# A change to a kernel

A Trainium2 kernel in Tile. Each change is traced through the code before it is run; then its result is given, and at the end why.

## The inputs

From the reference program:

~~~python
D_MODEL = 1024
BATCH = 1
SEQ = 128
DEPTH = 2
DEC_BATCH = 1
DEC_SEQ = 512
PAST_LEN = 128
GRID_W = 64
N_DIRS = 2
D_A = D_MODEL // 4
RW_HEAD = 64
H_A = D_A // RW_HEAD
LORA_W = 64
LORA_A = 64
LORA_G = 128
D_B = D_MODEL // 2
DIFF_DH = 64
H_B = D_B // (2 * DIFF_DH)
D_C = D_MODEL // 4
HY_ORDER = 2
HY_DIRS = 2
HY_BANDS = 16
HY_EMB = 1 + 2 * HY_BANDS
HY_FFN = 64
HY_TARGET = 1e-2
HY_SHORT_PCT = 0.3
HY_LONG_PCT = 1.5
D_FF = 4 * D_MODEL
ROPE_BASE = 10000.0
Q_BLOCK = 128
RMS_EPS = 1e-6
GN_EPS = 64e-5
COL_SIZES = (3 * D_A, 2 * LORA_W, 2 * LORA_A, LORA_G, D_B, D_B, D_B, 3 * D_C)
IN_COLS = sum(COL_SIZES)
kernel_name = 'hybrid_rwkv7_diffattn_hyena_dit_step'
_first_inputs = setup_inputs
_narrow_inputs = setup_inputs
~~~

The reference program's inputs, by name, type and shape:

~~~text
x_prompt: float32 [1, 128, 1024]
x_sample: float32 [1, 512, 1024]
state_rwkv: float32 [1, 2, 2, 4, 64, 64]
cache_k: float32 [1, 2, 128, 4, 2, 64]
cache_v: float32 [1, 2, 128, 4, 128]
c: float32 [1, 1024]
c_ctx: float32 [1024]
w_mod: float32 [2, 1024, 6144]
b_mod: float32 [2, 6144]
g_mix_pre: float32 [2, 1024]
g_mix_post: float32 [2, 1024]
g_ffn_pre: float32 [2, 1024]
g_ffn_post: float32 [2, 1024]
w_in: float32 [2, 1024, 3456]
rwkv_conv: float32 [2, 3, 768]
rwkv_w0: float32 [2, 2, 256]
rwkv_w2: float32 [2, 2, 64, 256]
rwkv_a0: float32 [2, 2, 256]
rwkv_a2: float32 [2, 2, 64, 256]
rwkv_g2: float32 [2, 128, 256]
rwkv_kk: float32 [2, 256]
rwkv_ka: float32 [2, 256]
rwkv_rk: float32 [2, 4, 64]
rwkv_ln_w: float32 [2, 256]
rwkv_ln_b: float32 [2, 256]
diff_lq1: float32 [2, 64]
diff_lk1: float32 [2, 64]
diff_lq2: float32 [2, 64]
diff_lk2: float32 [2, 64]
diff_subln: float32 [2, 128]
hy_conv_w: float32 [2, 3, 768]
hy_conv_b: float32 [2, 768]
hy_w1: float32 [2, 33, 64]
hy_b1: float32 [2, 64]
hy_freq: float32 [2, 64]
hy_w2: float32 [2, 64, 64]
hy_b2: float32 [2, 64]
hy_w3: float32 [2, 64, 1024]
hy_decay: float32 [2, 256]
hy_bias: float32 [2, 2, 256]
w_out: float32 [2, 1024, 1024]
w_ff1: float32 [2, 1024, 4096]
w_ff2: float32 [2, 4096, 1024]
~~~

## The kernel

This version passes the check below. Parts that the changes do not touch are left out, as marked.

~~~python
import math
from contextlib import ExitStack
import numpy as np
import concourse.bass as bass
import concourse.tile as tile
from concourse import mybir
F32 = mybir.dt.float32
F32R = mybir.dt.float32r
F16 = mybir.dt.float16
AF = mybir.ActivationFunctionType
ALU = mybir.AluOpType
AX = mybir.AxisListType
PSUM = bass.MemoryType.PSUM
P = 128
# ... lines 15 to 17 left out
T = TL + TC
NT = T // P
D = 1024
KD = D // P
# ... lines 22 to 25 left out
V_GMP, V_GFP, V_RCONV, V_W0, V_A0, V_KK, V_KA, V_RK, V_LNW, V_LNB = 0, 8, 16, 34, 38, 42, 44, 46, 48, 50
# ... lines 27 to 34 left out
def _consts():
    c = {}
    f32 = np.float32
    c["ident"] = np.eye(P, dtype=f32)
    s, t = np.meshgrid(np.arange(P), np.arange(P), indexing="ij")
    gm = np.stack([np.stack([s < t, s <= t], 1), np.stack([s > t, s >= t], 1)])
    c["gmask"] = np.ascontiguousarray(gm.transpose(1, 0, 2, 3).reshape(P, 4 * P)).astype(f32)
    tt, ss = s, t
    cm = []
    for d in range(2):
        for i in range(7):
            b = 1 << i
            lo, hi = (ss // b, tt // b) if d == 0 else (tt // b, ss // b)
            cm.append((tt == ss) | ((hi % 2 == 1) & (lo == hi - 1)))
    c["cmask"] = np.stack(cm, 1).astype(f32).reshape(P, 14 * P)
    f = np.arange(P)
# ... lines 51 to 61 stand in the diff
    ar, ac = rows[:, None].astype(f32) * inv, cols[:, None].astype(f32) * inv
    ang = np.concatenate([ar, ar, ac, ac], 1).astype(np.float64).T
    sgn = np.where((np.arange(64) // 16) % 2 == 0, -1.0, 1.0)[:, None]
    cs = np.stack([np.tile(np.cos(ang), (2, 1)), np.tile(np.sin(ang) * sgn, (2, 1))], 1)
    c["rope"] = cs.astype(f32).reshape(P, 2 * TL)
    embs = []
    tn = []
    for L, order in ((TL, np.concatenate([np.arange(0, TL, 2), np.arange(1, TL, 2)])), (TC, np.arange(TC))):
        tl = np.linspace(0.0, 1.0, L, dtype=f32)[:, None]
        an = (f32(2.0 * math.pi / L) * np.arange(L, dtype=f32))[:, None]
        bands = np.linspace(1e-4, 15, 16, dtype=f32)[None]
        z = (bands * an).astype(f32).astype(np.float64)
        e = np.concatenate([tl, np.cos(z), -np.sin(z)], 1).astype(f32)
        embs.append(e[order])
        tn.append(-tl[order, 0])
    c["emb"] = np.ascontiguousarray(np.concatenate(embs, 0).T)
    c["tneg"] = np.ascontiguousarray(np.concatenate(tn).reshape(NT, P).T)
# ... lines 79 to 82 left out
    for par in range(2):
        for fn in (np.cos, np.sin):
            m = fn(n[par::2][:, None] * th[None])
            fw.append(m)
            iv.append(m.T)
    def pack(ms):
        out = []
        for m in ms:
            h, l = _hl(m)
            for q in (h, l):
                out.append(q.reshape(-1, P, q.shape[1]).transpose(1, 0, 2).reshape(P, -1))
        return np.ascontiguousarray(np.stack(out, 1).reshape(P, -1))
# ... lines 95 to 99 left out
class Net:
    def __init__(self, ctx, tc, I, O, dbg=None, nl=NL):
        self.ctx, self.tc, self.nc, self.I, self.O = ctx, tc, tc.nc, I, O
        self.dbg = dbg or {}
        self.nl = nl
        self.n = 0
        self.rr = self.nff = 0
    def psum(self, c, **kw):
        for nm, n in kw.items():
            self.n += 1
            setattr(self, nm, c.enter_context(self.tc.tile_pool(name=f"{nm}_{self.n}", bufs=n, space=PSUM,
                                                                reuse_waits="tile")))
    def sb(self, c, name, bufs, side=None):
        self.n += 1
        kw = {} if side is None else {"side": side}
        return c.enter_context(self.tc.tile_pool(name=f"{name}_{self.n}", bufs=bufs, reuse_waits="tile", **kw))
    def t(self, pool, shape, dt=F32, tag=None, nm=None, bufs=None):
        self.n += 1
        nm = nm or tag
        kw = {} if bufs is None else {"bufs": bufs}
        return pool.tile(shape, dt, name=f"{nm}_{self.n}", tag=tag, **kw)
# ... lines 121 to 142 left out
    def tr(self, out, in_):
        self.nc.tensor.transpose(out, in_, self.ident)
# ... lines 145 to 149 left out
    def hl_tiles(self, pool):
        if pool is None:
# ... lines 152 to 161 left out
    def col(self, i, n=1, p0=0, p1=P):
        return self.vec[p0:p1, i:i + n]
    def setup(self):
        nc, tc, ctx, I = self.nc, self.tc, self.ctx, self.I
        ep = lambda *a, **k: ctx.enter_context(tc.tile_pool(*a, **k))
        self.pc = ep(name="const", bufs=1)
        self.pl = ep(name="layer", bufs=2)
        self.pwr, self.pwh, self.pwl = ep(name="wr", bufs=3), ep(name="wh", bufs=2), ep(name="wl", bufs=2)
        self.pA = ep(name="A", bufs=8)
        self.b1 = ep(name="b1", bufs=2, space=PSUM, side="right")
        self.pd = ep(name="dram", bufs=1, space=bass.MemoryType.DRAM)
        pc = self.pc
        def cload(name, shape, dt=F32):
            x = self.t(pc, shape, dt, name)
            (nc.sync if dt == F32 else nc.gpsimd).dma_start(x, I["k_" + name])
            return x
        cc = self.t(pc, [P, KD, 2], F32, "cc")
        nc.sync.dma_start(cc, I["cT"])
        self.sc = self.t(pc, [P, KD, 32], F32, "sc")
        nc.vector.memset(self.sc, 0.0)
        nc.scalar.activation(self.sc[:, :, 0:2], cc, AF.Silu)
# ... lines 183 to 193 stand in the diff
        self.hsum = cload("hsum", [P, 2])
# ... lines 195 to 208 stand in the diff
        pr = self.t(pl, [P, 2, 64], F32, "dpr", bufs=1)
        nc.vector.tensor_tensor(out=pr, in0=dv[:, 0::2], in1=dv[:, 1::2], op=ALU.mult)
        s = self.t(pl, [P, 2], F32, "dsum")
        nc.vector.tensor_reduce(out=s, in_=pr, axis=AX.X, op=ALU.add)
        e = self.t(pl, [P, 2], F32, "dexp")
        nc.scalar.activation(e, s, AF.Exp)
        nlam = self.t(pl, [P, 1], F32, "nlam")
        nc.vector.scalar_tensor_tensor(out=nlam, in0=e[:, 1:2], scalar=-lam0, in1=e[:, 0:1],
                                       op0=ALU.add, op1=ALU.subtract)
        slw = self.t(pl, [P, 1], F32, "slw")
        nc.vector.tensor_scalar(out=slw, in0=vec[:, V_SUBLN:V_SUBLN + 1], scalar1=(1.0 - lam0) * math.sqrt(128.0),
                                scalar2=None, op0=ALU.mult)
        omka = self.t(pl, [P, 2], F32, "omka")
        nc.vector.tensor_scalar(out=omka, in0=vec[:, V_KA:V_KA + 2], scalar1=-0.5, scalar2=1.0,
                                op0=ALU.mult, op1=ALU.add)
        hb = self.t(pl, [P, 8], F32, "hb")
        nc.vector.tensor_scalar(out=hb, in0=vec[:, V_W0:V_W0 + 8], scalar1=0.5, scalar2=None, op0=ALU.mult)
# ... lines 226 to 233 stand in the diff
                i = 2 * k + hf
                if l + g > 0 or 8 <= i < 11:
                    w = self.t(self.pwr, [P, 2, 512], F32, "wr")
                elif 11 <= i < 15:
                    w = self.t((self.pwh, self.pwl)[i % 2], [P, 2, 512], F32, ("wh", "wl")[i % 2])
# ... lines 239 to 253 stand in the diff
            nc.gpsimd.memset(gp, 1.0)
            for j in ((0, 1) if g == 1 else (2, 3)):
                nc.sync.dma_start(gp[32 * j:32 * j + 2], I["gpost"][l, g - 1, j % 2])
            nc.vector.tensor_tensor(out=rows, in0=rows, in1=gp, op=ALU.mult)
# ... lines 258 to 279 stand in the diff
        for a, j in enumerate(js):
            self.nc.sync.dma_start(d[:, a * 512:a * 512 + 512], rows[32 * j:32 * j + 2])
        return d
    def mod_gate(self, d, pool):
        out = []
        for c in range(2):
            g = self.t(pool, [P, 1024], F32, f"gate{c}", bufs=1)
            self.nc.sync.dma_start(g, d[c:c + 1].partition_broadcast(P))
            out.append(g.rearrange("p (a b) -> p a b", a=2))
        return out
# ... lines 290 to 306 stand in the diff
        if l + 1 < self.nl:
            yield from self.mods(l + 1, pool)
    def rstd(self, pool, ss, n, eps, shape, nm="rstd"):
# ... lines 310 to 316 stand in the diff
        ps = self.pb2("psA")
        def mm(k, i, a, b, hf):
            self.nc.tensor.matmul(ps[:, hf, :320], (h, l)[a][:, k * P:(k + 1) * P],
                                  act[b][k][:, hf * 320:hf * 320 + 320],
                                  start=k == 0 and i == 0, stop=k == KD - 1 and i == 2)
        parts = ((0, 0, 0), (1, 0, 1), (2, 1, 0))
        if apart:
            for hf in range(2):
                for k in range(KD):
                    for p in parts:
                        mm(k, *p, hf)
        else:
            for k in range(KD):
                for p in parts:
                    for hf in range(2):
                        mm(k, *p, hf)
        return ps[:, :, :320]
    def denseB(self, pss, srcs, act, order=None, need=None):
        n = len(srcs)
        order = order or range(n)
        for q, i in enumerate(order):
# ... lines 338 to 348 left out
    def five(self):
        return [self.pc1("psB") for _ in range(NT)]
# ... lines 351 to 362 left out
    def ff_split(self, w, x, nm, px):
# ... lines 364 to 366 left out
        for i, n in enumerate(nm):
# ... lines 368 to 386 left out
        ps = self.pc1("psF")[:, :320]
# ... lines 388 to 390 left out
    def ff_plain(self, sa, sb, px, A, tmp, f):
# ... lines 392 to 405 left out
        f += [self.t(tmp, [P, 2, T], F32R, "f") for _ in range(2)]
        self.ff_square(r, [(x[:, 0], x[:, 1]) for x in f])
        yield
    def ff_square(self, r, out):
        for i, (h, l) in enumerate(out):
# ... lines 411 to 413 left out
    def ff_pair(self, w, A, tmp, out):
# ... lines 415 to 417 left out
        add = lambda o, a, b, e=nc.vector, op=ALU.add: e.tensor_tensor(out=o, in0=a, in1=b, op=op)
        nc.scalar.copy(c12, self.ff_prod(w["B11"], A["A11"]))
        add(c11, c12, self.ff_prod(w["B21"], A["A12"]))
        nc.scalar.copy(c22, self.ff_prod(w["T1"], A["S1"]))
        add(c12, c12, self.ff_prod(w["T2"], A["S2"]))
# ... lines 423 to 428 left out
    def ff_first(self, ys):
        A = {"A11": [], "A12": []}
        for y in ys:
            x = self.t(self.pA, [P, 2, 2, 320], F32R, "A", "ffA")
            self.split(x[:, 0], x[:, 1], y[:, :, :320], "a", "v")
            for b in range(2):
                A[("A11", "A12")[b]].append((x[:, 0, b], x[:, 1, b]))
        return A
    def ff_rest(self, ys, A, pool, tmp):
        nc = self.nc
        v, g = nc.vector, nc.gpsimd
        tt = lambda e, o, a, b, op=ALU.subtract: e.tensor_tensor(out=o, in0=a, in1=b, op=op)
        tl = lambda pl, tg: self.t(pl, [P, 2, 2, 320], F32R, tg, "ffS")
        for n in ("A21", "A22", "S1", "S2", "S3", "S4"):
            A[n] = []
        t2s = []
        for i, y in enumerate(ys):
            if i % 2 == 0:
                t0 = tl(tmp, "f")
            x, t2 = t0[:, :, i % 2], tl(pool, "Ax")
            t2s.append(t2)
            self.split(x[:, 0], x[:, 1], y[:, 0, 320:], "a", "v")
# ... lines 451 to 457 stand in the diff
                t3 = tl(pool, "Ax")
            s = self.t(tmp, [P, 4, 320], F32, "f", "ffs")
            a11, a21, a12, a22 = y[:, 0, :320], y[:, 0, 320:], y[:, 1, :320], y[:, 1, 320:]
            tt(v, s[:, 0], a21, a22, ALU.add)
            tt(v, s[:, 1], s[:, 0], a11)
            tt(g, s[:, 2], a11, a21)
            tt(g, s[:, 3], a12, s[:, 1])
            self.split(t1[:, 0], t1[:, 1], s[:, :2], "a", "v")
            self.split(t2[:, 0, 1], t2[:, 1, 1], s[:, 2], "a", "v")
# ... lines 467 to 473 stand in the diff
        if bias is None:
            nc.scalar.activation(out, u, AF.Copy, scale=wc)
        else:
            nc.scalar.activation(out, u, AF.Identity, scale=wc, bias=bias)
        for a, b in ((0, TL), (TL, T)):
            nc.vector.scalar_tensor_tensor(out=out[:, a + 1:b], in0=u[:, a:b - 1], scalar=wm, in1=out[:, a + 1:b],
                                           op0=ALU.mult, op1=ALU.add)
            nc.vector.scalar_tensor_tensor(out=out[:, a:b - 1], in0=u[:, a + 1:b], scalar=wp, in1=out[:, a:b - 1],
                                           op0=ALU.mult, op1=ALU.add)
    def h2(self, x):
        return x.rearrange("p (h n) -> p h n", h=2)
    def mm640(self, lhsT, rhs, parts=P):
        ps = self.phz("ps640")
        pairs = lhsT if isinstance(lhsT, list) else [(lhsT, rhs)]
        for hf in range(2):
            for i, (a, b) in enumerate(pairs):
# ... lines 490 to 492 left out
    def headscale(self, pool, sq, n, eps, fn):
        nc = self.nc
        ps = self.pb1("pshs")
# ... lines 496 to 499 left out
        r = self.t(pool, [P, 2 * NT], F32, "hsr")
        nc.gpsimd.tensor_tensor(out=r, in0=m, in1=self.mhalf.to_broadcast([P, 2 * NT]), op=ALU.pow)
        rb = sq
        nc.vector.tensor_copy(rb.rearrange("p (j f) -> p j f", f=64), r.unsqueeze(2).to_broadcast([P, 2 * NT, 64]))
        yield
        for a, b in ((0, 384), (384, T)):
            ps = self.pb1("pshb")
            for j in range(a, b, P):
                self.tr(ps[:, j - a:j - a + P], rb[:, j:j + P])
            fn(slice(a, b), ps[:, :b - a])
            yield
    def attention(self, l, pool, head, fill):
        units = []
        stages = (self.at_scores, self.at_values, self.at_out)
        todo = [(h, j) for h in range(4) for j in range(NT)]
        nxt = head
# ... lines 516 to 522 stand in the diff
                if j == 2 and h < 3:
                    nxt = self.at_head(l, h + 1)
                units.append({"j": j, "h": h, "head": head})
            for k, f in enumerate(stages):
                if 0 <= n - k < len(todo):
                    f(units[n - k], pool)
            if n >= 16:
                next(fill, None)
        for _ in fill:
            pass
    def at_tile(self, nm):
        return self.t(self.pA, [P, 2, T], F32, "A", nm)
    def at_head(self, l, h):
        nc, I = self.nc, self.I
        rot = [(i + 16) % 32 for i in range(32)]
        kr = self.at_tile("kr").rearrange("p a t -> p (a t)")
# ... lines 539 to 565 left out
    def at_scores(self, u, pool):
# ... lines 567 to 571 left out
        for m in range(2):
# ... lines 573 to 583 left out
            pm.append(pe)
# ... lines 585 to 593 left out
    def at_values(self, u, pool):
        nc, w, nk, j = self.nc, u["w"], u["nk"], u["j"]
        wt = self.t(self.pwr, [P, 1024], F32, "wr", "awt")[:, :T]
        for i0 in range(0, nk, TL):
            w_ = min(TL, nk - i0)
            pst = self.pb1("pst")
            for i in range(w_ // P):
                self.tr(pst[:, i * P:(i + 1) * P], w[:, i0 + i * P:i0 + (i + 1) * P])
# ... lines 602 to 608 left out
    def at_out(self, u, pool):
# ... lines 610 to 616 left out
        nc.gpsimd.tensor_tensor(out=r, in0=sm, in1=self.mhalf, op=ALU.pow)
        nc.gpsimd.tensor_scalar(out=on, in0=o, scalar1=r, scalar2=None, op0=ALU.mult)
        psy = self.t(self.pst, [P, 512], F32, "pst", "psy")[:, :P]
        self.tr(psy, on)
# ... lines 621 to 636 left out
    def weave(*gens, back=None):
        gens = list(gens)
        while gens:
            for g in list(gens):
                try:
                    next(g)
                except StopIteration:
                    gens.remove(g)
            if back is not None:
                next(back, None)
    @staticmethod
    def mesh(*gens):
        gens = list(gens)
        while gens:
            for g in list(gens):
                try:
                    next(g)
# ... lines 654 to 660 left out
    def rw_operands(self, l, ur, pool, tmp):
        nc, I = self.nc, self.I
# ... lines 663 to 679 left out
        self.rw = [{"ug": ug, "g2": g2} for _ in range(2)]
# ... lines 681 to 699 left out
        def tail(p):
            w = self.rw[p]
            toks = [pair("tok") for _ in range(2)]
            for d, tok in enumerate(toks):
# ... lines 704 to 715 left out
    def rw_begin(self, pool, pG):
# ... lines 717 to 726 left out
        self.inv = [self.rw_inverse(G, pG, pool, i) for i, G in enumerate(self.gs[0] + self.gs[1])]
        for g in self.inv[:2]:
            for _ in range(2):
                next(g)
                yield
    def rw_scan(self, l, pool, pG, fin, back):
# ... lines 733 to 743 left out
        def inv_at(g, tick):
            for _ in range(tick):
# ... lines 746 to 771 left out
        actors += [inv_at(g, max(4 * i - 2, 0)) for i, g in enumerate(self.inv)]
        self.weave(*actors, finish_when(0), finish_when(1), back=back)
        for _ in back:
            pass
    def each640(self, pairs, fn):
        for hf in range(2):
            sl = slice(hf * 320, hf * 320 + 320)
            ps = self.pb1("ps640")[:, :320]
            for i, (a, b) in enumerate(pairs):
# ... lines 781 to 783 left out
    def rw_prep(self, l, p, d, w, tw, ua, w2, a2, smask, S, pair, pool, psm):
        nc, I = self.nc, self.I
# ... lines 786 to 809 left out
        nc.vector.tensor_tensor(out=v5(L), in0=v5(L), in1=lm.unsqueeze(2).to_broadcast([P, NT, P]), op=ALU.subtract)
# ... lines 811 to 847 left out
    def tokmajor(self, out, src):
        for a, b in ((0, 384), (384, T)):
            ps = self.pb1("pstr")
            for j in range(a, b, P):
                self.tr(ps[:, j - a:j - a + P], src[:, j:j + P])
# ... lines 853 to 856 left out
    def rw_inverse(self, G, pG, pool, ci):
# ... lines 858 to 870 left out
        for i, (s, j) in enumerate(ent):
# ... lines 872 to 875 left out
            gm = self.gmask[:, s["d"]].rearrange("p (a t) -> p a t", a=2).unsqueeze(1).to_broadcast([P, 2, 2, P])
# ... lines 877 to 886 left out
        nc.gpsimd.tensor_tensor(out=m16.rearrange("p (i e) t -> p i e t", i=2), in0=gb[:, :, :, 0],
                                in1=self.ident.unsqueeze(1).unsqueeze(1).to_broadcast([P, 2, 2, P]), op=ALU.add)
        if mixed:
            vw = lambda x: x.rearrange("p (i e) t -> p i e t", i=2)
            cm = lambda i, f=0: self.cmask[:, ::-1 if f else 1, i].unsqueeze(2).to_broadcast([P, 2, 2, P])
        else:
            vw = lambda x: x
            cm = lambda i, f=0: self.cmask[:, d ^ f, i].unsqueeze(1).to_broadcast([P, 4, P])
        ps = self.bank4(self.px, "px")
# ... lines 896 to 919 left out
        ps = self.bank4(self.px, "px")
# ... lines 921 to 924 left out
        ps = self.bank4(self.px, "px")
# ... lines 926 to 980 left out
                nc.tensor.matmul(py[es], SA[:, es], gb[:, i, e, 1], start=False, stop=True)
            if j in done:
                nc.vector.tensor_tensor(out=yacc[:, j], in0=yacc[:, j], in1=py, op=ALU.add)
            else:
                nc.scalar.copy(yacc[:, j], py)
                done.add(j)
            if lat:
                s["cur"] = 1 - s["cur"]
            yield
    def sinp(self, pool, out, x, shape):
        nc = self.nc
        q = self.t(pool, shape, F32, "hs", "hq")
        nc.vector.tensor_scalar(out=q, in0=x, scalar1=1.0 / (2.0 * math.pi), scalar2=MAGIC, op0=ALU.mult, op1=ALU.add)
        nc.vector.tensor_scalar(out=q, in0=q, scalar1=-MAGIC, scalar2=None, op0=ALU.add)
        nc.vector.scalar_tensor_tensor(out=x, in0=q, scalar=-TWO_PI_HI, in1=x, op0=ALU.mult, op1=ALU.add)
# ... lines 996 to 1019 stand in the diff
                nc.vector.tensor_scalar(out=self.h2(a), in0=ps, scalar1=vec[:64, b:b + 1],
                                        scalar2=vec[:64, V_FREQ:V_FREQ + 1], op0=ALU.add, op1=ALU.mult)
                h = self.t(tp, [P, T], F32, "hh", bufs=3)
                self.sinp(tp, h[:64], a, [64, T])
                if i == 0:
                    h = h[:64]
# ... lines 1026 to 1032 stand in the diff
            for i in range(NT):
# ... lines 1034 to 1040 stand in the diff
        m = self.t(tp, [P, 8], F32, "hnm")
        for o in range(2):
            fts = []
            acc = None
            for i in range(NT):
                ps = self.pb1("psh")
                nc.tensor.matmul(ps, f["h"][:, i * P:(i + 1) * P], f["w3"][:, o * 512:o * 512 + 512],
                                 start=True, stop=True)
                ft = self.t(tp, [P, 2, 256], F32, "hft", bufs=6)
                nc.vector.tensor_tensor(out=ft, in0=ps.rearrange("p (d c) -> p d c", d=2),
                                        in1=f["dc"][i].unsqueeze(1).to_broadcast([P, 2, 256]), op=ALU.mult)
                if i in (0, 4):
                    nc.vector.memset(ft[0:1, 1], 0.0)
                fts.append(ft)
                sq = self.t(tp, [P, 2, 256], F32, "hsq")
                nc.scalar.activation(sq, ft, AF.Square)
# ... lines 1057 to 1061 left out
                if i in (3, 4):
                    psn = self.pb1("psn")
                    for ct in range(2):
                        for dd in range(2):
                            nc.tensor.matmul(psn[:, ct:ct + 1], acc[:, dd, ct * P:(ct + 1) * P], self.ones,
# ... lines 1067 to 1069 left out
            for cs, op in enumerate((ALU.add, ALU.subtract)):
                spl = []
                for i, ft in enumerate(fts):
                    s = self.t(tp, [P, 256], F32, "hpm")
                    nc.vector.tensor_tensor(out=s, in0=ft[:, 0], in1=ft[:, 1], op=op)
                    hh = self.t(tp, [P, 256], F32R, "hph", bufs=10)
                    hl = self.t(tp, [P, 256], F32R, "hpl", bufs=10)
                    self.split(hh, hl, s, "a", "v" if i % 2 else "g")
                    spl.append((hh, hl))
                F = self.t(tp, [P, 2, 512], F32, "hF", bufs=1)
# ... lines 1080 to 1086 left out
                od = self.t(tp, [P, 512], F32, "hod", bufs=1)
# ... lines 1088 to 1096 left out
                g = self.t(tp, [P, 256], F32, "hG")
                nc.scalar.copy(g, ps[:, :256])
                nc.sync.dma_start(self.Fd[l][o, cs, :, 1024:], g)
        nc.gpsimd.tensor_tensor(out=nrm, in0=m, in1=self.mhalf.to_broadcast([P, 8]), op=ALU.pow)
        nc.gpsimd.tensor_scalar(out=nrm[:, :4], in0=nrm[:, :4], scalar1=1.0 / 512, scalar2=None, op0=ALU.mult)
        nc.gpsimd.tensor_scalar(out=nrm[:, 4:], in0=nrm[:, 4:], scalar1=1.0 / 128, scalar2=None, op0=ALU.mult)
    def cload(self, pool, shape, src, tag, bufs):
        x = self.t(pool, shape, F32R, tag, bufs=bufs)
        self.nc.gpsimd.dma_start(x, src)
        return x
    def hyena_consts(self, pool):
        f = [self.cload(pool, [P, 1024], self.I["k_dftf"][:, i * 1024:(i + 1) * 1024], f"dftf{i}", 1) for i in range(4)]
        f = [x.rearrange("p (q k c) -> p q k c", q=2, k=2) for x in f]
        self.dftf = {(par, cs): f[2 * par + cs] for par in range(2) for cs in range(2)}
        c = self.cload(pool, [P, 1024], self.I["k_dftc"], "dftc", 1)
        self.dftc = c.rearrange("p (s q c) -> p s q c", s=4, q=2)
    def dft_piece(self, pool, src, par, cs):
        i = par * 2 + cs
        x = self.cload(pool, [P, 1024], self.I[src][:, i * 1024:(i + 1) * 1024], "dft", 4)
        return x.rearrange("p (q k c) -> p q k c", q=2, k=2)
    def long_conv(self, l, o, z, gate, pool, last=False):
# ... lines 1118 to 1122 left out
        for cs in range(2):
            f = self.t(pool, [P, 1280], F32, "F", bufs=3)
            nc.sync.dma_start(f, self.Fd[l][o, cs])
            F.append(f)
        zs = []
        for a, b in ((0, 2), (2, 4), (4, 5)):
            ps = c2(self.pb1("psz"))
            for i in range(a, b):
                for ct in range(2):
# ... lines 1132 to 1136 left out
                    self.tr(ps[:, i - a, ct * P:(ct + 1) * P], src)
# ... lines 1138 to 1143 left out
        for cs in range(2):
# ... lines 1145 to 1159 left out
            Z.append((zf, zm))
        ps = self.pb1("psz")
# ... lines 1162 to 1165 left out
        def cmul(zr, zi, fr, fi, w):
            t1, t2, t3 = (c2(H(F32, "cm"))[:, :w] for _ in range(3))
# ... lines 1168 to 1176 left out
        yc = cmul(zc[:, 0:1], zc[:, 1:2], F[0][:, 1024:].unsqueeze(1), F[1][:, 1024:].unsqueeze(1), 1)
# ... lines 1178 to 1187 left out
        for y in yc:
            h, lo = c2(H(F32R, "ch"))[:, :1], c2(H(F32R, "cl"))[:, :1]
            self.split(h, lo, y, "a", "g")
            cf.append((h[:, 0], lo[:, 0]))
        im = {(par, cs): self.dft_piece(pool, "k_dfti", par, cs) for par in range(2) for cs in range(2)}
        outs = []
        for ct in range(2):
# ... lines 1195 to 1216 left out
            outs.append(y)
        return outs
    def hyena(self, l, x, pool):
        c = self.cload(pool, [P, 1024], self.I["k_dftc"], "dftc", 1)
# ... lines 1221 to 1239 left out
    def norm_tok(self, x, out, pool, junk=None):
        nc = self.nc
        ss = self.t(pool, [P, 1], F32, "ss")
        nc.scalar.activation(out if junk is None else junk, x, AF.Square, accum_out=ss)
        r = self.rstd(pool, ss, D, 1e-6, [P, 1])
        nc.vector.tensor_scalar(out=out, in0=x, scalar1=r, scalar2=None, op0=ALU.mult)
    def act_tiles(self):
        x = [self.t(self.pA, [P, 2, T], F32R, "A", f"act{k}") for k in range(KD)]
        return [y[:, 0] for y in x], [y[:, 1] for y in x]
    def norm_raw(self, xn, j0, j1, G, S, ys):
        nc = self.nc
        a, b = j0 * P, j1 * P
        for i in range(4):
            for q in range(2):
                k = i + 4 * q
                y = ys[i][:, q]
                ps = self.pb1("pstr")
                for j in range(j0, j1):
                    self.tr(ps[:, j * P - a:j * P - a + P], xn[j][:, k * P:(k + 1) * P])
# ... lines 1259 to 1265 left out
    def norm_feat(self, xn, j0, j1, G, S, act, pool, two=False):
# ... lines 1267 to 1269 left out
        for k in range(KD):
            ps = self.pb2("pstr")[:, 0] if two else self.pb1("pstr")
            for j in range(j0, j1):
                self.tr(ps[:, j * P - a:j * P - a + P], xn[j][:, k * P:(k + 1) * P])
            y = self.t(pool, [P, 384], F32, "hT") if two else self.t(pool, [P, 2, T], F32, "ym", "hT")[:, 0]
            m = min(b, TL) - a
            nc.scalar.activation(y[:, :m], ps[:, :m], AF.Identity, scale=G[:, k, 0:1], bias=S[:, k, 0:1])
            if b > TL:
                nc.vector.tensor_scalar(out=y[:, m:w], in0=ps[:, m:w], scalar1=G[:, k, 1:2], scalar2=S[:, k, 1:2],
                                        op0=ALU.mult, op1=ALU.add)
            self.split(act[0][k][:, a:b], act[1][k][:, a:b], y[:, :w], "a" if k % 2 else "v", "g" if k % 4 == 0 else "v")
    def prologue(self, xsrc, setup):
        nc = self.nc
        with ExitStack() as c:
            self.psum(c, b2=2, hz=1)
            ph = self.sb(c, "hf", 2, "right")
# ... lines 1286 to 1297 stand in the diff
                x = self.t(px, [P, D], F32, "xl")
# ... lines 1299 to 1308 stand in the diff
    def column(self, l, i, act, out, apart=False, scale=1.0):
        ps = self.denseA(self.I["w_in"][l, i], act, apart)
        self.nc.scalar.activation(self.h2(out), ps, AF.Copy, scale=scale)
        if "u" in self.dbg:
            self.nc.sync.dma_start(self.dbg["u"][i], out)
    def hyena_rwkv_columns(self, l, act, pR, ph, stack):
        hx = []
        for i in range(6):
            u = self.t(ph, [P, T], F32, "uhr", bufs=2)
            self.column(l, 17 + i, act, u, i < 2)
            x = self.t(ph, [P, T], F32, f"hx{i}")
            self.conv(u, V_HCONV + i, 6, x, bias=self.col(V_HCB + i))
            hx.append(x)
        self.hyena(l, hx, self.sb(stack, "hy", 1))
        ur = [None] * 9
        for i in (6, 7, 8, 0, 2, 4, 1, 3, 5):
            x = self.t(pR, [P, T], F32, "S", f"u{i}")
            if i < 6:
                u = self.t(ph, [P, T], F32, "uhr", bufs=2)
# ... lines 1328 to 1334 left out
        nc, I, O = self.nc, self.I, self.O
# ... lines 1336 to 1355 left out
    def layer(self, l, act, xsrc, xdst):
        nc, tc, I, O = self.nc, self.tc, self.I, self.O
        self.vec = self.vecs[l]
        last = l == self.nl - 1
        self.nlam, self.slw, self.omka, self.hb, self.hka = self.sm[l]
        dram = lambda nm, shape: self.t(self.pd, shape, F32, f"{nm}{l}")
        self.Yd = [dram(f"mix{i}_", [P, T]) for i in range(KD)]
        self.Qd = [dram(f"qk{i}_", [P, T]) for i in range(8)]
# ... lines 1364 to 1369 left out
        with ExitStack() as c1:
# ... lines 1371 to 1377 left out
            for _ in self.rw_operands(l, ur, (pk, prw), (ptmp, psm)):
                pass
            head0 = self.qkv_columns(l, act, ptmp)
        cR.close()
        prs, prg = self.sb(c, "rs", 2, "right"), self.sb(c, "rg", 2, "right")
# ... lines 1383 to 1389 left out
        d1, S2, G2, d2 = late
        with ExitStack() as c0:
# ... lines 1392 to 1396 left out
            with ExitStack() as c:
# ... lines 1398 to 1401 left out
                mix = [[None] * KD, [None] * KD]
# ... lines 1403 to 1408 left out
                for j, ps in self.dense_apart(ws, mix):
# ... lines 1410 to 1413 left out
                    if "x1" in self.dbg:
                        nc.sync.dma_start(self.dbg["x1"][j], x)
                    self.norm_tok(x, acc[j], pm)
                    if j == 2:
                        ys = [self.t(self.pA, [P, 2, T], F32, "A", "yr") if i < 2 else
                              self.t(pm, [P, 2, T], F32, "ym", "yr") for i in range(4)]
                        self.norm_raw(acc, 0, 3, G2, S2, ys)
                        A = self.ff_first(ys)
            cx = ExitStack()
            pax = self.sb(cx, "Ax", 6, "right")
            pf = self.sb(c0, "f", 8)
            wsrc = lambda p: (I["w_ff1"][l, 2 * p], I["w_ff1"][l, 2 * p + 1])
            fresh = lambda: [self.t(pf, [P, 2, T], F32R, "f") for _ in range(2)]
            parts = lambda fs: [(x[:, 0], x[:, 1]) for x in fs]
            for ch in range(4):
                f = []
# ... lines 1430 to 1447 stand in the diff
                    w = self.ff_load(wsrc(q)[0], pwx)
                    self.ff_load_rest(w, wsrc(q)[1], pwx)
                    self.ff_pair(w, A, pm, parts(f[p]))
                fs = [x for y in f for x in y]
                fh, fl = [x[:, 0] for x in fs], [x[:, 1] for x in fs]
                if ch == 3:
                    cx.close()
                    px = self.sb(c0, "x", 2, "right")
                    gate = self.mod_gate(d2, px)
                for hf in range(2):
                    src = [I["w_ff2"][l, ch, hf, i] for i in range(4)]
                    hs = slice(hf * 512, hf * 512 + 512)
                    if ch < 3 or hf == 0:
                        pss = self.five()
                        self.denseB(pss, src, (fh, fl))
# ... lines 1463 to 1469 left out
            ws = [self.load_w(x, pwx if i < 2 else px) for i, x in enumerate(src)]
            for j, ps in self.dense_apart(ws, (fh, fl)):
# ... lines 1472 to 1477 left out
                if not last:
                    self.norm_tok(x, acc[j], pm)
                    if j == 2:
                        self.norm_feat(acc, 0, 3, self.G1, self.S1, act, pm)
            if not last:
                self.norm_feat(acc, 3, 5, self.G1, self.S1, act, pm)
        return act
    def run(self):
        setup = self.setup()
        next(setup)
        x0 = self.I["x"]
        xs = [x0] + [self.t(self.pd, [NT, P, D], F32, f"x2_{l}") for l in range(self.nl - 1)] + [self.O["y"]]
        self.Fd = [self.t(self.pd, [2, 2, P, 1280], F32, f"spec{l}") for l in range(self.nl)]
        act = self.prologue(x0, setup)
        for l in range(self.nl):
            act = self.layer(l, act, xs[l], xs[l + 1])
_COLS_A = list(range(1152, 2176)) + list(range(0, 1152)) + list(range(2688, 3456))
def _arrays(inp):
    A = np.ascontiguousarray
    g = {k: np.asarray(v) for k, v in inp.items()}
    r = {}
    r["x"] = A(np.concatenate([g["x_sample"][0], g["x_prompt"][0]], 0).reshape(NT, P, D))
    r["cT"] = A(np.stack([g["c"][0], g["c_ctx"]], 1).reshape(KD, P, 2).transpose(1, 0, 2))
    wi = g["w_in"][:, :, _COLS_A].reshape(NL, KD, P, 23, P)
    r["w_in"] = A(wi.transpose(0, 3, 2, 1, 4)).reshape(NL, 23, P, KD * P)
    r["w_v"] = A(g["w_in"][:, :, 2176:2688].reshape(NL, 4, 2, P, 512).transpose(0, 1, 3, 2, 4)).reshape(NL, 4, P, 1024)
    r["w_out"] = A(g["w_out"].reshape(NL, 4, 2, P, 2, 512).transpose(0, 4, 1, 3, 2, 5)).reshape(NL, 2, 4, P, 1024)
    r["w_ff1"] = A(g["w_ff1"].reshape(NL, KD, P, 32, P).transpose(0, 3, 2, 1, 4)).reshape(NL, 32, P, 1024)
    r["w_ff2"] = A(g["w_ff2"].reshape(NL, 4, 4, 2, P, 2, 512).transpose(0, 1, 5, 2, 4, 3, 6)).reshape(
        NL, 4, 2, 4, P, 1024)
    wm = g["w_mod"].reshape(NL, KD, P, 3, 2, 2, 512)
    r["w_mod"] = A(wm.transpose(0, 3, 1, 4, 2, 5, 6)).reshape(NL, 3, KD, 2, P, 2, 512)
    r["bmod"] = A(np.repeat(g["b_mod"].reshape(NL, 3, 4, 1, 512), 2, 3))
    gp = np.stack([g["g_mix_post"], g["g_ffn_post"]], 1).reshape(NL, 2, 2, 1, 512)
    r["gpost"] = A(np.repeat(gp, 2, 3))
    def cols(x):
        return x.reshape(NL, -1, P).transpose(0, 2, 1)
    def pad(x):
        return np.concatenate([x, np.zeros_like(x)], 1)[:, :, None]
    vec = np.concatenate([
        cols(g["g_mix_pre"]), cols(g["g_ffn_pre"]), cols(g["rwkv_conv"]), cols(g["rwkv_w0"]), cols(g["rwkv_a0"]),
        cols(g["rwkv_kk"]), cols(g["rwkv_ka"]), cols(g["rwkv_rk"]), cols(g["rwkv_ln_w"]), cols(g["rwkv_ln_b"]),
        cols(g["hy_conv_w"]), cols(g["hy_conv_b"]), cols(g["hy_bias"]), cols(g["diff_subln"]),
        pad(g["hy_b1"]), pad(g["hy_freq"]), pad(g["hy_b2"])], 2)
    assert vec.shape[2] == NV
    r["vec"] = A(vec)
    dv = np.stack([g["diff_lq1"], g["diff_lk1"], g["diff_lq2"], g["diff_lk2"]], 1)
    r["dvec"] = A(np.broadcast_to(dv[:, None], (NL, P, 4, 64)))
    r["hdec"] = A(np.broadcast_to(g["hy_decay"][:, None], (NL, P, 256)))
    r["w2"], r["a2"] = A(g["rwkv_w2"].reshape(NL, P, 256)), A(g["rwkv_a2"].reshape(NL, P, 256))
    r["g2"] = A(g["rwkv_g2"])
    r["stT"] = A(g["state_rwkv"][0].transpose(0, 1, 2, 4, 3)).reshape(NL, 2, 2, P, 64)
    r["cache_kT"] = A(g["cache_k"][0].transpose(0, 2, 3, 4, 1)).reshape(NL, 4, P, P)
    r["cache_v"] = A(g["cache_v"][0].reshape(NL, P, 512))
# ... lines 1532 to 1537 left out
def _results(o):
    y = o["y"].reshape(T, D)
    st = o["stT"].reshape(NL, 2, 4, 64, 64).transpose(0, 1, 2, 4, 3)[None]
    ck = o["ck"].reshape(NL, 4, 2, 64, P).transpose(0, 4, 1, 2, 3)[None]
    cv = o["cv"].reshape(NL, P, 4, P)[None]
    A = np.ascontiguousarray
    return A(y[None, TL:]), A(y[None, :TL]), A(st), A(ck), A(cv)
def kernel(**inputs):
# ... lines 1546 to 1549 left out
    I = {k: nc.dram_tensor(f"in_{k}_dram", v.shape, mybir.dt.from_np(v.dtype), kind="ExternalInput").ap()
# ... lines 1551 to 1556 left out
~~~

## The check

Each version is built for the chip and then run in the instruction-level simulator with its race detector on. The run must end, and the outputs must be finite and agree with the reference within bounds. A version can fail by a data race, a semaphore race, a deadlock, NaN or inf, wrong values, a read of memory that it has not written, or a refusal by the build. The simulator fills memory that was never written with NaN and refuses most reads of bytes that still belong to an earlier tile. Tile gives a tile its slot at its first write; tiles of one tag take their slots in the order in which the code first writes them, while other ready work may be reordered; a deadlock over slots is found when the kernel is built.

## Change 1, to the kernel above

~~~diff
--- before.py
+++ after.py
@@ -51,11 +51,6 @@
     hs = (f[:, None] // 64 == np.arange(2)[None]).astype(f32)
     c["hsum"] = hs
     c["bones"] = (f[:, None] // 64 == f[None] // 64).astype(f32)
-    i2 = np.zeros((P, 4, 2), f32)
-    for j in range(4):
-        for r in range(2):
-            i2[32 * j + r, j, r] = 1
-    c["i2"] = i2.reshape(P, 8)
     rows = np.arange(TL) // 64
     cols = np.arange(TL) % 64
     inv = (10000.0 ** (-np.arange(0, 32, 2, dtype=f32) / f32(32))).astype(f32)
@@ -183,11 +178,13 @@
         self.vecs = [self.t(pc, [P, NV], F32, f"vec{l}") for l in range(NL)]
         self.sm = {}
         self.nrm = [self.t(pc, [P, 8], F32, f"nrm{l}") for l in range(NL)]
-        self.i2 = cload("i2", [P, 8]).rearrange("p (a b) -> p a b", a=4)
+        self.mhalf = self.t(pc, [P, 1], F32, "mhalf")
+        nc.vector.memset(self.mhalf, -0.5)
+        self.ones = self.t(pc, [P, 1], F32, "ones")
+        nc.vector.memset(self.ones, 1.0)
+        yield
         self.ident = cload("ident", [P, P])
         self.tneg = cload("tneg", [P, NT])
-        self.mhalf = self.t(pc, [P, 1], F32, "mhalf")
-        nc.vector.memset(self.mhalf, -0.5)
         yield
         self.gmask = cload("gmask", [P, 4 * P]).rearrange("p (d q) -> p d q", d=2)
         self.cmask = cload("cmask", [P, 14 * P], F16).rearrange("p (d i t) -> p d i t", d=2, i=7)
@@ -195,14 +192,11 @@
         self.bones = cload("bones", [P, P])
         self.id16 = self.t(pc, [P, P], F16, "id16")
         nc.vector.tensor_copy(self.id16, self.ident)
-        self.ones = self.t(pc, [P, 1], F32, "ones")
-        nc.vector.memset(self.ones, 1.0)
         yield
     def small(self, l):
         nc, I = self.nc, self.I
         pl = self.pl
         vec = self.vecs[l]
-        nc.sync.dma_start(vec, I["vec"][l])
         dv = self.t(pl, [P, 4, 64], F32, "dv", bufs=1)
         nc.sync.dma_start(dv, I["dvec"][l])
         lam0 = 0.8 - 0.6 * math.exp(-0.3 * l)
@@ -226,8 +220,15 @@
         hka = self.t(pl, [P, 2], F32, "hka")
         nc.vector.tensor_scalar(out=hka, in0=vec[:, V_KA:V_KA + 2], scalar1=0.5, scalar2=None, op0=ALU.mult)
         self.sm[l] = (nlam, slw, omka, hb, hka)
+    def mod_bias(self, l, g, pool):
+        bm = self.mt(pool, "mbias")
+        self.nc.gpsimd.memset(bm, 0.0)
+        for j in range(4):
+            self.nc.sync.dma_start(bm[32 * j:32 * j + 2], self.I["bmod"][l, g, j])
+        return bm
     def mod_group(self, l, g, pool, res):
         nc, I = self.nc, self.I
+        bm = None
         ps = self.t(self.pm, [P, 512], F32, self.pmtag, "psmod")
         for k in range(KD):
             for hf in range(2):
@@ -239,15 +240,15 @@
                 else:
                     w = self.at_tile("wmod").rearrange("p a t -> p (a t)")[:, :1024].rearrange("p (a b) -> p a b", a=2)
                 nc.sync.dma_start(w, I["w_mod"][l, g, k, hf])
+                if l + g == 0 and i == 8:
+                    bm = self.mod_bias(l, g, pool)
                 for jj in range(2):
                     j = 2 * hf + jj
                     nc.tensor.matmul(ps[32 * j:32 * j + 32], self.sc[:, k], w[:, jj], start=k == 0, stop=k == KD - 1)
                 yield
         rows = self.mt(pool, "mrow")
-        bm = self.mt(pool, "mbias")
-        nc.gpsimd.memset(bm, 0.0)
-        for j in range(4):
-            nc.sync.dma_start(bm[32 * j:32 * j + 2], I["bmod"][l, g, j])
+        if bm is None:
+            bm = self.mod_bias(l, g, pool)
         nc.vector.tensor_tensor(out=rows, in0=ps, in1=bm, op=ALU.add)
         if g > 0:
             gp = self.mt(pool, "mpost")
@@ -258,22 +259,23 @@
         res.append(rows)
     def mt(self, pool, nm):
         return self.t(pool, [P, T], F32, "S", nm)[:, :512]
-    def mod_cols(self, rows, js):
+    def mod_cols(self, rows):
         ps = self.t(self.pm, [P, 512], F32, self.pmtag, "pscol")
-        for a, j in enumerate(js):
-            for q in range(4):
-                o = (a * 4 + q) * 2
-                self.nc.tensor.matmul(ps[:, o:o + 2], rows[:, q * P:(q + 1) * P], self.i2[:, j], start=True, stop=True)
-        return ps[:, :16].rearrange("p (k c) -> p k c", c=2)
+        for q in range(4):
+            self.tr(ps[:, q * P:(q + 1) * P], rows[:, q * P:(q + 1) * P])
+        v = ps.rearrange("p (q j c) -> p j q c", q=4, j=4)
+        return lambda j: lambda a: v[:, j + a, :, 0:2]
     def mod_scale(self, ps, gi, nm, vec):
         g = self.t(self.pl, [P, KD, 2], F32, nm)
-        self.nc.vector.scalar_tensor_tensor(out=g, in0=ps, scalar=1.0,
-                                            in1=vec[:, gi:gi + 8].unsqueeze(2).to_broadcast([P, KD, 2]),
-                                            op0=ALU.add, op1=ALU.mult)
+        for a in range(2):
+            gain = vec[:, gi + 4 * a:gi + 4 * a + 4].unsqueeze(2).to_broadcast([P, 4, 2])
+            self.nc.vector.scalar_tensor_tensor(out=g[:, 4 * a:4 * a + 4], in0=ps(a), scalar=1.0, in1=gain,
+                                                op0=ALU.add, op1=ALU.mult)
         return g
     def mod_shift(self, ps, nm):
         s = self.t(self.pl, [P, KD, 2], F32, nm)
-        self.nc.vector.tensor_copy(s, ps)
+        for a in range(2):
+            self.nc.vector.tensor_copy(s[:, 4 * a:4 * a + 4], ps(a))
         return s
     def mod_rows(self, rows, js):
         d = self.t(self.pd, [2, 1024], F32, f"grow{self.n}")
@@ -290,17 +292,18 @@
     def mods(self, l, pool):
         rs = []
         yield from self.mod_group(l, 0, pool, rs)
-        self.S1 = self.mod_shift(self.mod_cols(rs[0], (0, 1)), "S1")
-        self.G1 = self.mod_scale(self.mod_cols(rs[0], (2, 3)), V_GMP, "G1", self.vecs[l])
+        cols = self.mod_cols(rs[0])
+        self.S1 = self.mod_shift(cols(0), "S1")
+        self.G1 = self.mod_scale(cols(2), V_GMP, "G1", self.vecs[l])
         yield
     def mods_late(self, l, pool, out):
         rs = []
         yield from self.mod_group(l, 1, pool, rs)
         d1 = self.mod_rows(rs[0], (0, 1))
-        S2 = self.mod_shift(self.mod_cols(rs[0], (2, 3)), "S2")
+        S2 = self.mod_shift(self.mod_cols(rs[0])(2), "S2")
         yield
         yield from self.mod_group(l, 2, pool, rs)
-        G2 = self.mod_scale(self.mod_cols(rs[1], (0, 1)), V_GFP, "G2", self.vecs[l])
+        G2 = self.mod_scale(self.mod_cols(rs[1])(0), V_GFP, "G2", self.vecs[l])
         d2 = self.mod_rows(rs[1], (2, 3))
         out += [d1, S2, G2, d2]
         yield
@@ -310,7 +313,8 @@
         r = self.t(pool, shape, F32, nm + "m")
         self.nc.gpsimd.tensor_scalar(out=r, in0=ss, scalar1=1.0 / n, scalar2=eps, op0=ALU.mult, op1=ALU.add)
         o = self.t(pool, shape, F32, nm)
-        self.nc.gpsimd.tensor_tensor(out=o, in0=r, in1=self.mhalf[:shape[0]].to_broadcast(shape), op=ALU.pow)
+        self.last_rstd = self.nc.gpsimd.tensor_tensor(
+            out=o, in0=r, in1=self.mhalf[:shape[0]].to_broadcast(shape), op=ALU.pow).ins
         return o
     def denseA(self, src, act, apart=False):
         h, l = self.load_w(src)
@@ -451,7 +455,6 @@
             self.split(t2[:, 0, 0], t2[:, 1, 0], y[:, 1, 320:], "a", "v")
             A["A21"].append((x[:, 0], x[:, 1]))
             A["A22"].append((t2[:, 0, 0], t2[:, 1, 0]))
-        yield
         for i, y in enumerate(ys):
             t1, t2 = tl(self.pA, "A"), t2s[i]
             if i % 2 == 0:
@@ -467,7 +470,6 @@
             self.split(t3[:, 0, i % 2], t3[:, 1, i % 2], s[:, 3], "a", "v")
             for n, x, q in (("S1", t1, 0), ("S2", t1, 1), ("S3", t2, 1), ("S4", t3, i % 2)):
                 A[n].append((x[:, 0, q], x[:, 1, q]))
-        yield
     def conv(self, u, w0, step, out, bias=None):
         nc = self.nc
         wm, wc, wp = (self.col(w0 + j * step) for j in range(3))
@@ -516,7 +518,7 @@
         for n in range(len(todo) + 2):
             if n < len(todo):
                 h, j = todo[n]
-                if j == 0:
+                if j == 1:
                     head = nxt
                     self.at_v(l, h, head)
                     head["yb"] = self.t(pool, [P, T], F32, "yb", bufs=1)
@@ -996,24 +998,32 @@
         nc.vector.scalar_tensor_tensor(out=x, in0=q, scalar=-TWO_PI_LO, in1=x, op0=ALU.mult, op1=ALU.add)
         nc.vector.tensor_scalar(out=x, in0=x, scalar1=3.14159250, scalar2=-3.14159250, op0=ALU.min, op1=ALU.max)
         nc.scalar.activation(out, x, AF.Sin)
-    def filter_nets(self, tp):
+    def filter_loads(self, tp, setup, between):
         nc, I = self.nc, self.I
         emb = self.t(tp, [33, T], F32, "emb", bufs=1)
         nc.sync.dma_start(emb, I["k_emb"])
         out = []
         for l in range(self.nl):
+            nc.sync.dma_start(self.vecs[l], I["vec"][l])
             hw1 = self.t(tp, [33, 64], F32, "hw1")
             nc.sync.dma_start(hw1, I["hy_w1"][l])
+            next(between)
             hw2 = self.t(tp, [64, 64], F32, "hw2")
             nc.sync.dma_start(hw2, I["hy_w2"][l])
-            hw3 = self.t(tp, [P, 1024], F32, "hw3")
+            out.append({"w": (hw1, hw2), "h": emb})
+        next(setup)
+        for l, f in enumerate(out):
+            hw3 = f["w3"] = self.t(tp, [P, 1024], F32, "hw3")
             nc.gpsimd.memset(hw3[64:], 0.0)
             nc.sync.dma_start(hw3[:64], I["hy_w3"][l])
-            dec = self.t(tp, [P, 256], F32, "hdec")
+            next(between)
+            dec = f["dec"] = self.t(tp, [P, 256], F32, "hdec")
             nc.sync.dma_start(dec, I["hdec"][l])
-            out.append({"w": (hw1, hw2), "w3": hw3, "dec": dec, "h": emb})
+        return out
+    def filter_nets(self, nets, tp):
+        nc = self.nc
         for i, b in enumerate((V_B1, V_B2)):
-            for l, f in enumerate(out):
+            for l, f in enumerate(nets):
                 vec = self.vecs[l]
                 ps = self.mm640(f["w"][i], f["h"], 64)
                 a = self.t(tp, [64, T], F32, "hs", "ha")
@@ -1026,7 +1036,7 @@
                 else:
                     nc.gpsimd.memset(h[64:], 0.0)
                 f["h"] = h
-        for f in out:
+        for f in nets:
             dec = f["dec"]
             nc.scalar.activation(dec, dec, AF.Abs)
             f["dc"] = []
@@ -1034,7 +1044,6 @@
                 dc = self.t(tp, [P, 256], F32, "hdc", bufs=6)
                 nc.scalar.activation(dc, dec, AF.Exp, scale=self.tneg[:, i:i + 1])
                 f["dc"].append(dc)
-        return out
     def filter_spectra(self, l, f, tp):
         nc = self.nc
         nrm = self.nrm[l]
@@ -1286,12 +1295,11 @@
             pn = self.sb(c, "n", 2)
             px = self.sb(c, "nx", 5)
             self.pm, self.pmtag = self.b2, "b2"
-            for i in range(self.nl):
-                self.small(i)
-            nets = self.filter_nets(ph)
-            for _ in self.mods(0, pn):
+            mods = self.mods(0, pn)
+            nets = self.filter_loads(ph, setup, mods)
+            self.filter_nets(nets, ph)
+            for _ in mods:
                 pass
-            next(setup)
             act = self.act_tiles()
             xn = []
             for j in range(NT):
@@ -1299,10 +1307,16 @@
                 nc.sync.dma_start(x, xsrc[j])
                 self.norm_tok(x, x, pn, self.t(px, [P, D], F16, "xj", bufs=1))
                 xn.append(x)
+                if j == 1:
+                    with self.tc.issue_after(self.last_rstd):
+                        self.hyena_consts(ph)
                 if j == 2:
                     self.norm_feat(xn, 0, 3, self.G1, self.S1, act, pn, True)
             self.norm_feat(xn, 3, 5, self.G1, self.S1, act, pn, True)
-            self.hyena_consts(ph)
+            with self.tc.issue_after(self.last_rstd):
+                next(setup)
+            for i in range(self.nl):
+                self.small(i)
             for i in range(self.nl):
                 self.filter_spectra(i, nets[i], ph)
         return act
@@ -1430,18 +1444,14 @@
                 if ch == 0:
                     f = [[], []]
                     g = [self.ff_plain(*wsrc(p), (pwx, None)[p], A, pf, f[p]) for p in range(2)]
-                    for _ in range(2):
-                        for x in g:
-                            next(x)
-                    rest = self.ff_rest(ys, A, pax, pf)
+                    for x in g:
+                        next(x)
                     self.norm_raw(acc, 3, 4, G2, S2, ys)
                     self.norm_raw(acc, 4, 5, G2, S2, ys)
-                    next(rest)
-                    for _ in g[0]:
-                        pass
-                    next(rest)
-                    for _ in g[1]:
-                        pass
+                    self.ff_rest(ys, A, pax, pf)
+                    for x in g:
+                        for _ in x:
+                            pass
                 for p in range(len(f), 4):
                     f.append(fresh())
                     q = 4 * ch + p
~~~

### Trace

1. The diff, hunk by hunk.
   - `_consts`: `i2` is dropped.
   - `setup`: `mhalf` and `ones` move into the first part. A new `yield` stands before `ident` and `tneg`, and `id16` stays in the last part.
   - `small`: the load of `vec` is dropped.
   - `mod_bias` is new (tag "S"). `mod_group` calls it at `i == 8` for layer 0, group 0.
   - `mod_cols`: four transposes into one [P, 512] PSUM bank replace the `i2` matmuls. `mod_scale` and `mod_shift` work in two halves, and their callers change.
   - `rstd` stores `self.last_rstd`.
   - `ff_rest`: both `yield`s are removed, and its caller is reordered.
   - `attention`: `if j == 0` becomes `if j == 1`.
   - `filter_loads` is split from `filter_nets`.
   - `prologue`: `hyena_consts`, the last part of `setup` and `small` move, two of them under `issue_after`.

2. Setup parts. `run` takes part one (`sc`, `vecs`, `mhalf`, `ones`). `filter_loads` takes part two (`ident`, `tneg`) with `next(setup)`. `prologue` takes part three. Three `next` calls meet three `yield`s, so no StopIteration arises. Is `ident` there before its first reader? `mod_cols` runs in `for _ in mods`, after `filter_loads` has returned. `tneg` is read in `filter_nets`, also later. `i2` has no reader left in the printed lines.

3. Who writes `vecs[l]` before it is read? `nc.sync.dma_start(self.vecs[l], I["vec"][l])` in `filter_loads` precedes `filter_nets` (V_B1), `mod_scale` and `small` for both layers. Tile orders these by tracked dependences.

4. Four `next(between)` calls with nl = 2 give `mod_group` trips i = 0 to 3. Each loads a "wmod" tile and runs two matmuls, M = 32, into quadrants j = 0,1 or 2,3 of one bank. Each quadrant holds one accumulation group over k. The Trainium skill (PSUM page) makes groups in different quadrants independent. `mm640` uses the separate pool `hz`, so the work put between trips does not clear their bits. At i = 8, `bm` takes one "S" slot of `pn`, and `rows` takes the second. No `gp` is made for g = 0, so two slots suffice.

5. `mod_cols` by numbers. `rows` is [128, 512]; row 32j + c holds value c of chunk j. All 32 columns of `sc` are written (zeros past 1), and `bm` is memset to 0, so the padding is finite. The transpose of chunk q puts feature on the partition and 32j + c in the column. `"p (q j c) -> p j q c"` has c = 32, and `v[:, j + a, :, 0:2]` is [P, 4, 2], landing in `g[:, 4*a:4*a+4]`. The old index was k = 4a + q, which is the same. S1 takes j = 0,1, G1 takes 2,3, S2 takes 2,3 and G2 takes 0,1, all as before. The transposes need no accumulation, and fp32 operands suit both sides. VectorE reads one PSUM input per instruction, which is legal.

6. `issue_after(self.last_rstd)`: the edge runs from the GpSimd pow of token tile 1 (later 4) to the GpSimd instructions traced inside the `with` block. The pow needs only earlier loads and the Square, so no cycle closes. `dftf`, `dftc` and `id16` still precede `filter_spectra`. `small` precedes any read of `self.sm[l]` in `layer`.

7. `ff_rest` without yields: the printed lines and the diff context hold only the two removed ones, so calling it runs it whole. `norm_raw` for blocks 3 and 4 comes before it, so `y[:, 0, 320:]` is written. The generators of `ff_plain` are then drained. Their inner lines are left out, so how far one `next` goes is not visible; both lists A21 and A22 are filled before the drain.

8. `attention`. Does moving the guard to `j == 1` only delay `at_v`? The line `head = nxt` stands under the same guard. Trips with NT = 5:
   - n = 0, (h, j) = (0, 0): `head` is the argument, and the unit holds head 0. No V and no "yb" yet; only `at_scores` runs.
   - n = 1, (0, 1): `head = nxt` is head 0 again; `at_v` and `head["yb"]` are made before `at_values` runs for unit 0. Head 0 is served.
   - n = 2: `nxt = at_head(l, 1)`.
   - n = 5, (1, 0): the guard is false, so `head` is still head 0. The unit is `{"j": 0, "h": 1, "head": head 0}`.
   - n = 6, (1, 1): `head` becomes head 1, which gets its own V and a new "yb" [P, 640].
   - n = 7: `at_out` handles unit (1, 0), whose dict is head 0's.
   Units (2, 0) at n = 10 and (3, 0) at n = 15 are the same.

9. What follows from the stale dict? The bodies of `at_scores` and `at_out` are partly left out, but each receives `u`, and `yb` lives only in `u["head"]`. Block 0 of head 1 is computed with head 0's tensors, and its result goes to columns 0:128 of head 0's `yb`. Head 1's `yb` gets writes only from units (1, 1) to (1, 4), columns 128:640. Nothing else printed writes its columns 0:128.

10. Does anything read those columns? `yb` spans all T = 640 tokens and is collected once per head, so its consumer takes the whole row. The tag "yb" has `bufs=1`, so head 1's tile takes the slot that held head 0's. Its first 128 columns still carry the earlier tile's bytes when the whole tile is read. The consumer line itself is left out. If it instead read per block, the outcome would be wrong values for block 0 of heads 1 to 3.

11. Could the late reads of head 0 deadlock? Head 0's V is read at n = 6, after `at_v` for head 1 is traced; with one V slot the new write would wait on a read that depends only on earlier scores. The V tag is left out, so this stays merely possible.

12. Weighing. The modulation, setup and filter moves close. The attention guard leaves three units with the previous head's dict on every schedule. The forecast is that the run stops at the read of head 1's `yb`, whose first 128 columns were never written in that tile and belong to the earlier one. Wrong values come next, since they appear only at the final comparison; a slot deadlock is third.

Verdict before the run: it reads memory that it has not written, or goes out of bounds (chance of passing: 3 in 100).

### Result

The version read memory that it had not written, or went out of bounds.

~~~text
RuntimeError: Attempt to read data for sbuf tensor yb_925_4065 (id: 707) accessed memory that's potentially conflicting with
  - yb_823_3806 (line 115, 
~~~

## Trying a fix

Steps 8 to 10 found this fault. The message, cut after "(line 115, ", names `yb_925_4065` as the tile read and `yb_823_3806` as the conflicting one, likely head 1's and head 0's `yb` in the one "yb" slot. The guard must again take `nxt` at each head's block 0, so `j == 0` returns.

~~~diff
--- before.py
+++ after.py
@@ -519,5 +519,5 @@
             if n < len(todo):
                 h, j = todo[n]
-                if j == 1:
+                if j == 0:
                     head = nxt
                     self.at_v(l, h, head)
~~~

With `j == 0`, units (1, 0), (2, 0) and (3, 0) carry their own head's dict, so all five blocks of each `yb` are written before it is read, as in the passing kernel. No tile or slot is added. What remains is a fault that the stop hid, in the modulation layout, the moved prologue loads with `issue_after`, or the reordered `ff_rest`; the trace found those sound, though some bodies are left out. Chance of passing: 90 in 100.

The patched version passed the check.

The run confirms that the simulator's check passes with `j == 0`; the patched version was not run on a chip. The patch cures the fault and adds no order beyond the kernel before the change. It gives up one part of the change, the one-trip delay of `at_v` and of making "yb". The printed code shows no second place to mend. The other hunks passed together, so none is proven alone.

## Why change 1 failed

The rule that decides is that the simulator refuses most reads of bytes that still belong to an earlier tile, this one among them; it comes from the stated check and the message. Before the change, `if j == 0:` protected these lines: the dict was switched in the same trip that appended the head's first unit. A chip would be harmed too (not run): the first block of heads 1 to 3 is computed from the previous head's dict.

The trace in hindsight. The forecast was right, and by the true cause. Step 8 decided it by running n = 5, 6 and 7. One statement of step 9 is false: head 1's "yb" is not written only by units (1, 1) to (1, 4), since unit (2, 0) also carries head 1's dict. It reaches `at_out` at n = 12, after head 1's last unit at n = 11, so the forecast stands. The result bears on the doubt of step 10: a reader does reach the unwritten part of "yb" before any final comparison. It also settles step 11: a simulator message means that the build ended, so no slot deadlock was found. The patched version still reuses the one "yb" slot and passes. Steps 9 and 10 rested on left-out lines of `at_out` for the columns 0:128 and 128:640 and for the consumer. Step 7 leaned on the left-out inner lines of `ff_plain`.

To carry over. When a guard that switches a per-head dict moves inside a software-pipelined loop, list for each head's first unit which dict is appended with it, and count the blocks that each head's tile then receives before it is read.
